# A change to a kernel

A Trainium2 kernel in raw Bass. Each change is traced through the code before it is run; then its result is given, and at the end why.

## The inputs

From the reference program:

~~~python
D_MODEL = 1024
BATCH = 1
SEQ = 256
DEPTH = 2
N_NSA_HEADS = 8
N_NSA_KV = 2
NSA_GROUP = N_NSA_HEADS // N_NSA_KV
N_SB_HEADS = 4
N_FOX_HEADS = 4
HEAD_DIM = D_MODEL // (N_NSA_HEADS + N_SB_HEADS + N_FOX_HEADS)
MIX_WIDTH = (N_NSA_HEADS + N_SB_HEADS + N_FOX_HEADS) * HEAD_DIM
ROPE_DIM = HEAD_DIM // 4
ROPE_THETA = 500000.0
CMP_BLOCK = 32
CMP_STRIDE = 16
CMP_HIDDEN = HEAD_DIM
SEL_BLOCK = 64
SEL_TOPK = 16
WINDOW = 512
Q_BLOCK = 128
SEL_Q_BLOCK = 32
MEM_LEN = 256
N_MEM_HEADS = 4
MEM_HEAD_DIM = 64
D_FF = 2816
CONV_WIDTH = 3
EPS = 1e-6
NSA_Q = N_NSA_HEADS * HEAD_DIM
NSA_KV = N_NSA_KV * HEAD_DIM
NSA_GATES = 3 * N_NSA_HEADS
SB_W = N_SB_HEADS * HEAD_DIM
FOX_W = N_FOX_HEADS * HEAD_DIM
IN_COLS = NSA_Q + 6 * NSA_KV + NSA_GATES + 3 * SB_W + 3 * FOX_W + N_FOX_HEADS
GRID_W = 64
CTX_LEN = 256
N_MIXERS = 2
RET_HEADS = 4
RET_QK_DIM = D_MODEL // RET_HEADS
RET_V_DIM = 2 * D_MODEL // RET_HEADS
RET_CHUNK = 128
DECAY_EXP_FWD = 5.0
DECAY_EXP_BWD = 5.5
def setup_inputs(seed=0):
    out = dict(first_inputs(seed))
    for name, value in second_inputs(seed + 1).items():
        if name != "x":
            out[name + "_2"] = value
    return out
def setup_inputs(seed=0):
    import zlib
    import numpy as np
    out = dict(_drawn_inputs(seed))
    spreads = {}
    factors = {'norm_mix': 3.144,
     'b_forget': 3.522,
     'cmp_pe_k': 8.0,
     'norm_cross': 8.0,
     'norm_mem': 8.0,
     'conv_b': 4.748,
     'norm_mix_2': 3.9,
     'norm_ffn_2': 6.535,
     'final_norm_2': 2.715}
    for name, (base, spread) in spreads.items():
        noise = np.random.default_rng([zlib.crc32(name.encode()), seed]).standard_normal(out[name].shape)
        drawn = base * np.exp(spread * noise) if base else spread * noise
        out[name] = __import__('jax').numpy.asarray(drawn.astype(out[name].dtype))
    for name, factor in factors.items():
        out[name] = (out[name] * factor).astype(out[name].dtype)
    return out
~~~

## The kernel

This version passes the check below. Parts that the changes do not touch are left out, as marked.

~~~python
import numpy as np
from contextlib import ExitStack
import concourse.bass as bass
from concourse import mybir
S = 256
D = 1024
KB = D // 128
DEPTH = 2
DH = 64
D_FF = 2816
FB = D_FF // 128
NC_BLK = 16
# ... lines 13 to 15 left out
EPS = 1e-6
# ... lines 17 to 21 left out
FIRST = ["qkv", "mk", "out", "mq", "mv", "mo", "up", "down"]
# ... lines 23 to 33 left out
def stage_table():
    table, r, p, j = [], 0, 0, 0
    for name, i, n, ada in STAGES:
        steps = n // 2
# ... lines 38 to 45 left out
TABLE, N_STREAM = stage_table()
# ... lines 47 to 55 left out
def _take(n):
    _v[0] += n
    return _v[0] - n
V_MIX = _take(2 * KB)
# ... lines 60 to 66 left out
V_ADAB = _take(2 * 48)
V_MIX2 = _take(2 * KB)
V_FFN2 = _take(2 * KB)
V_CW2 = _take(3 * KB)
V_FINAL = _take(KB)
V_FINAL1 = _take(KB)
NV = _v[0]
# ... lines 74 to 79 stand in the diff
C_NONE = _take(128)
C_MQK = _take(128)
C_MKQ = _take(128)
C_CMP = _take(2 * NC_BLK)
C_BM = _take(8)
C_SUM4 = _take(2 * NC_BLK)
C_SUMG = _take(28)
NCONST = _v[0]
def constants():
# ... lines 89 to 103 left out
        for g in range(2):
            c[:, C_BM + 2 * j + g] = (np.arange(128) // NC_BLK == g * 4 + j) & (np.arange(128) % NC_BLK < N_CMP)
# ... lines 106 to 111 stand in the diff
    ang = inv[:, None] * np.arange(S)[None, :]
    cos, sin = np.ones((64, S)), np.zeros((64, S))
# ... lines 114 to 120 left out
    for half, pos in enumerate((t // 64, t % 64)):
# ... lines 122 to 135 left out
class Chain:
    def __init__(self, eng, sem):
        self.eng, self.sem, self.n, self.i, self.per = eng, sem, 0, None, 0
    def value(self):
        return self.n if self.i is None else self.i * self.per + self.n
    def link(self, ins):
        ins.then_inc(self.sem, 1)
        self.n += 1
        self.eng.wait_ge(self.sem, self.value())
# ... lines 145 to 149 left out
def transformer(nc, xT_d, memT_d, ctxT_d, cond_d, stream_d, vecs_d, const_d, rope1_d, rope2_d, decay_d,
# ... lines 151 to 154 left out
    with ctx:
        def sb(name, shape, dt=F32):
            return ctx.enter_context(nc.sbuf_tensor(name, shape, dt))
        def sem(name):
            return ctx.enter_context(nc.semaphore(name))
# ... lines 160 to 164 left out
        AHs = sb("AH", [128, KB, 2, S + 2], F32R)
        ALs = sb("AL", [128, KB, 2, S + 2], F32R)
        AH, AL = AHs[:, :, :, 0:S], ALs[:, :, :, 0:S]
        scr = sb("scr", [128, 8, S])
        scr1, scr2 = scr[:, 0:4, :], scr[:, 4:8, :]
        rms = sb("rms", [128, S])
        rstd1 = sb("rstd", [128, S + 2])
        rstd = rstd1[:, 0:S]
        rstd_m = sb("rstd_m", [128, S])
        vecs = sb("vecs", [128, NV])
        const = sb("const", [128, NCONST])
# ... lines 176 to 186 left out
        CC = sb("CC", [128, S])
# ... lines 188 to 197 left out
        cvs = sb("cv", [128, 2, S + 2])
        cv = cvs[:, :, 0:S]
        prod = sb("prod", [128, S])
        PcT = prod
        crow = sb("crow", [128, PIECE])
        mod = sb("mod", [128, DEPTH * 48])
        modc = sb("modc", [128, 2 * KB])
        gs = sb("gs", [128, 6, KB])
# ... lines 206 to 208 left out
        def at(name, shape, kb, dt=F32):
            return nc.alloc_sbuf_tensor_at(name, shape, dt, offset=arena_at + kb * 1024)
        P = at("P", [128, 22, S], 0)
        memT = at("memT", [128, KB, S], 48)
        MH = at("MH", [128, KB, S], 0, F32R)
        ML = at("ML", [128, KB, S], 8, F32R)
# ... lines 215 to 224 left out
        us = mk
        Vm = at("Vm", [128, 4, 128], 64)
        swapped = [at("swapped0", [128, 2, S], 66), mq]
# ... lines 228 to 230 left out
        FH = at("FH", [128, FB, S], 0, F32R)
        FL = at("FL", [128, FB, S], 22, F32R)
# ... lines 233 to 238 stand in the diff
        V2L = at("V2L", [128, 4, 512], 48, F32R)
        GL = at("GL", [128, 16, S], 8, F32R)
        GH = at("GH", [128, 16, S], 56, F32R)
        D2 = at("D2", [128, 2, 4 * S], 72)
        rope2 = at("rope2", [128, 4 * S], 56)
        ctxT = at("ctxT", [128, KB, S], 48)
# ... lines 245 to 248 left out
        accs = ctx.enter_context(nc.psum_tensor("accs", [128, 4, 512], F32))
        projs = ctx.enter_context(nc.psum_tensor("projs", [128, 2, 512], F32))
        acc = [accs[:, i, :] for i in range(4)]
        proj = [projs[:, i, :] for i in range(2)]
        ob = [ctx.enter_context(nc.psum_tensor(f"ob{i}", [128, 512], F32)) for i in range(2)]
        misc = ob[1]
# ... lines 255 to 260 stand in the diff
        in_rope1, in_rope2, in_gw, in_w1v, in_w1k, in_w2 = (
            sem(n) for n in ("in_rope1", "in_rope2", "in_gw", "in_w1v", "in_w1k", "in_w2"))
# ... lines 263 to 265 left out
        consumed = sem("consumed")
        wh_ready = sem("wh_ready")
        mm_done = sem("mm_done")
        bank_free = [sem("bank_free0"), sem("bank_free1")]
        sq_ready, sq_used, rms_ready = sem("sq_ready"), sem("sq_used"), sem("rms_ready")
        t_ready, nh_ready, nl_ready = sem("t_ready"), sem("nh_ready"), sem("nl_ready")
        x_ready = sem("x_ready")
# ... lines 273 to 277 left out
        swap_used, cos_done, rope_done = sem("swap_used"), sem("cos_done"), sem("rope_done")
# ... lines 279 to 290 left out
        in_cond, mod_ready, ret_sc, ret_w, ret_o, ret_g, ret_sq, ret_ms, ret_rms, ret_t, ret_h, ret_l = (
            sem(n) for n in ("in_cond", "mod_ready", "ret_sc", "ret_w", "ret_o", "ret_g", "ret_sq", "ret_ms", "ret_rms", "ret_t", "ret_h", "ret_l"))
        y_ready, out_done, ret_v = sem("y_ready"), sem("out_done"), sem("ret_v")
        both_ready = sem("both_ready")
# ... lines 295 to 300 stand in the diff
        ret_wh, ret_wl, ret_vh = sem("ret_wh"), sem("ret_wl"), sem("ret_vh")
        still_ready = sem("still_ready")
# ... lines 303 to 318 left out
        def tiles(un):
            return ((0, 0, 256), (1, 256, 256)) if un["kind"] == "full" else ((0, 0, 128), (1, 128, 256))
# ... lines 321 to 329 stand in the diff
            return scr[:, 4 * (u % 2):4 * (u % 2) + 4, :].rearrange("p (g a) n -> p g (a n)", g=2)
        def mod_of(layer, c):
            return mod[:, 48 * layer + KB * c:48 * layer + KB * c + KB]
        def is_first(step):
            return type(step) is int and step == 0
        def loop(eng, steps, step, chain=None, per=0, peel=0):
            for i in range(peel):
                step(i, False)
            if steps > 1:
                with eng.Fori(peel, steps - 1) as i:
# ... lines 340 to 342 left out
                if chain:
                    chain.leave(steps - 1)
# ... lines 345 to 351 stand in the diff
            sp.dma_start(x[:, 4:8, :], xT_d[:, 4:8, :]).then_inc(in_x2, 16)
            for r in range(RING):
                sp.dma_start(ring[:, r, :], stream_d[r]).then_inc(arrived[r], 16)
                if r == 2:
                    sp.dma_start(vecs[:, V_MIX + KB:], vecs_d[:, V_MIX + KB:]).then_inc(in_vec, 16)
                    sp.dma_start(const[:, early:], const_d[:, early:]).then_inc(in_const, 16)
                if r == 3:
                    sp.dma_start(memT[:], memT_d).then_inc(in_mem, 16)
                if r >= LAG:
                    sp.wait_ge(arrived[r - LAG], 16)
                    sp.sem_inc(loaded, 1)
# ... lines 363 to 383 left out
        def _(act):
# ... lines 385 to 396 left out
            def weights(k, evac=None, per=0, peel=0, before=None, tail=None, after=None, evac_first=False, banks=True, late=None, raw=None):
                st = TABLE[k]
                def step(i, last):
                    if last and raw:
                        split_ahead(TABLE[k + 1]["r0"] + 1)
                        act.wait_ge(mm_done, i * 2 + (st["p0"] + 1))
                        split_both(TABLE[k + 1]["r0"])
                        raw()
                        return
                    if late and is_first(i):
                        late()
                    if late and is_first(i) and not last:
                        for s in range(2):
                            act.wait_ge(mm_done, st["p0"] + s + 1)
                            split(next_piece(st, i, s), s)
                        if evac:
                            evac(0, 0)
                        return
                    for s in range(2):
                        if last and s == 1 and tail:
                            tail()
                        act.wait_ge(mm_done, i * 2 + (st["p0"] + s + 1))
                        if before:
                            before(i, s)
                        if evac and evac_first:
                            evac(i, s)
                        if not last:
                            split(next_piece(st, i, s), s)
                        elif k + 1 < len(TABLE):
                            split(TABLE[k + 1]["r0"] + s, s)
                        if late and evac and s == 0 and type(i) is int and i == 1:
                            evac(0, 1)
                            continue
                        if late and evac and s == 1 and type(i) is int and i == 1:
                            evac(1, 0)
                        if evac and not evac_first:
                            evac(i, s)
                if after:
                    for i in range(st["steps"]):
                        step(i, i + 1 == st["steps"])
                        after(i)
                else:
                    loop(act, st["steps"], step, chain, per, peel)
                if evac and banks:
                    n["q"] += st["steps"]
# ... lines 442 to 444 left out
            def copy_to(dst, scale=1.0):
                def evac(i, s):
                    A(dst(i * 2 + s), proj[s][:, 0:S], ACT.Copy, scale=scale).then_inc(bank_free[s], 1)
# ... lines 448 to 457 left out
            def squares(blocks):
                def go():
                    act.preload_act_table(ACT.Sqrt)
                    for kb in range(KB):
                        x_is(n["x"] + kb // blocks + 1)
                        square(x, n["norm"], kb)
                return go
            def root():
                act.wait_ge(sq_used, 8 * n["norm"] + 8)
                A(rms[:], misc[:, 0:S], ACT.Sqrt, bias=eps, scale=1.0 / D).then_inc(rms_ready, 1)
                n["norm"] += 1
            def raw_high(gain, kb, sel):
                A(high_of(kb, sel), x[:, kb, :], ACT.Copy, scale=gain[:, kb:kb + 1]).then_inc(nh_ready, 1)
            def raw_squares():
                for kb in range(KB):
                    A(scr[:, kb, :], x[:, kb, :], ACT.Square).then_inc(sq_ready, 1)
                act.preload_act_table(ACT.Sqrt)
                act.wait_ge(sq_used, 8 * n["norm"] + 8)
# ... lines 476 to 496 stand in the diff
                A(AH[:, kb, sel, :], scr2[:, kb % 4, :], ACT.Identity,
                  bias=0.0 if shift is None else shift[:, kb:kb + 1]).then_inc(nh_ready, 1)
            def norm(src, shift=None, sel=0, final=False, squared=False, ahead=None, between=None):
                if not squared:
                    for kb in range(KB):
                        square(src, n["norm"], kb)
# ... lines 503 to 570 left out
            for i in range(DEPTH):
                k0 = i * len(FIRST)
                if i == 0:
                    gain = vecs[:, V_MIX:V_MIX + KB]
# ... lines 575 to 693 left out
                def up(step, s):
# ... lines 695 to 703 left out
                    A(cv[:, s, :], us[:, s, :], ACT.Identity, bias=cb, scale=w2).then_inc(tap_ready, 1)
# ... lines 705 to 708 left out
                    if s == 1:
                        act.wait_ge(conv_ready, step * 2 + (n["conv"] + 1))
                        A(cv[:, 0, :], cv[:, 0, :], ACT.Silu).then_inc(silu_ready, 1)
                weights(k0 + 6, up, peel=2, late=raw_root)
                upper(FB - 1, n["pair"] + FB)
                n["pair"] += FB
                n["conv"] += 2 * FB
# ... lines 716 to 723 stand in the diff
                    if s == 0:
                        if is_first(step):
                            act.preload_act_table(ACT.Silu)
                        act.wait_ge(bank_free[0], step + (n["q"] + 2))
                        A(cv[:, 0, :], cv[:, 0, :], ACT.Silu, bias=cvs[:, 0, S:S + 1]).then_inc(silu_ready, 1)
                    else:
                        upper(step, step + (n["pair"] + 1))
                weights(k, swiglu, peel=2, late=raw_root)
                n["pair"] += FB
                if layer == 0:
                    raw_norm(k + 1, gs[:, 2, :], 0, 1, shift=mod_of(1, 0), ready=3)
# ... lines 735 to 763 stand in the diff
            def context(step):
                if step in (0, 1):
# ... lines 766 to 789 stand in the diff
            def decayed_high(h):
                act.wait_ge(ret_w, 2 * h + 2)
                A(W2H[:, h, :, :], scr1, ACT.Copy).then_inc(ret_wh, 1)
            def ret_squares(h):
                act.wait_ge(ret_o, h + 1)
                for b in range(2):
                    A(scr2[:, 2 * b:2 * b + 2, :].rearrange("p a n -> p (a n)"), ob[b][:], ACT.Square).then_inc(ret_sq, 1)
            def ret_root(h):
                act.wait_ge(ret_ms, h + 1)
                A(rms[:], proj[0][:, S:2 * S], ACT.Sqrt, bias=eps, scale=1.0 / (32 * 512)).then_inc(ret_rms, 1)
            def ret_quarters(h):
                act.wait_ge(ret_q, h + 1)
                A(rms[:], proj[0][:, 0:S], ACT.Copy).then_inc(ret_qs, 1)
# ... lines 803 to 856 left out
        def _(dve):
# ... lines 858 to 866 left out
            def bank(step, s):
                return acc[2 + s] if type(step) is int and step == 1 else proj[s]
# ... lines 869 to 891 left out
            def weights(k, evac=None, per=0, peel=False, before=None, gate=None, into_x=False, after=None, raw=None, ahead=None, late=None):
# ... lines 893 to 974 left out
                if evac:
                    n["q"] += st["steps"]
            def lower(step, count):
                dve.wait_ge(fh_ready, count)
                V.tensor_tensor(FL[:, step, :], prod[:], FH[:, step, :].bitcast(F32), ALU.subtract).then_inc(fl2_ready, 1)
            def root(dst=None):
# ... lines 981 to 988 stand in the diff
            def raw_lows(gain, sel, shift=None):
                m = n["split"]
# ... lines 991 to 998 stand in the diff
            def low(m, kb, sel=0, shift=None):
                dve.wait_ge(nh_ready, 8 * m + kb + 1)
                hi = AH[:, kb, sel, :].bitcast(F32)
                if shift is None:
                    V.tensor_tensor(AL[:, kb, sel, :], scr2[:, kb % 4, :], hi, ALU.subtract).then_inc(nl_ready, 1)
                else:
                    V.scalar_tensor_tensor(out=AL[:, kb, sel, :], in0=scr2[:, kb % 4, :], scalar=shift[:, kb:kb + 1],
                                           in1=hi, op0=ALU.add, op1=ALU.subtract).then_inc(nl_ready, 1)
            def norm(src, gain, sel=0, shift=None, final=None):
# ... lines 1008 to 1073 left out
            V.memset(fw[:], 0.0).then_inc(setup_v, 1)
            V.memset(kcmp[:], 0.0).then_inc(setup_v, 1)
            V.memset(rstd1[:, S:S + 2], 1.0).then_inc(setup_v, 1)
# ... lines 1077 to 1082 stand in the diff
                    dve.wait_ge(in_gain, 16)
                    dve.wait_ge(in_x, 16)
                    dve.wait_ge(in_x2, 16)
                    raw_lows(vecs[:, V_MIX:V_MIX + KB], 0)
# ... lines 1087 to 1089 left out
                def sine(part, nb):
                    dve.wait_ge(in_swap[part % 2], 32 * (2 * i + part // 2 + 1))
                    V.tensor_tensor(cv[:, 0:nb, :], swapped[part % 2][:, 0:nb, :],
                                    rope1[:, 1, :].unsqueeze(1).to_broadcast([128, nb, S]), ALU.mult).then_inc(swap_used, 1)
                    dve.wait_ge(swap_used, 4 * i + part + 1)
# ... lines 1095 to 1193 left out
                def up(step, s):
# ... lines 1195 to 1199 left out
                    V.scalar_tensor_tensor(out=cv[:, s, 2:S], in0=us[:, s, 0:S - 2], scalar=vecs[:, bass.ds(j + cw, 1)],
                                           in1=cv[:, s, 2:S], op0=ALU.mult, op1=ALU.add).then_inc(conv_ready, 1)
                    if s == 1:
# ... lines 1203 to 1206 left out
                        V.tensor_tensor(prod[:], cv[:, 0, :], cv[:, 1, :], ALU.mult).then_inc(prod_ready, 1)
                weights(k0 + 6, up, per=2, before=taken, late=root)
# ... lines 1209 to 1211 left out
                n["silu"] += FB
                n["gated"] += FB
# ... lines 1214 to 1248 stand in the diff
                    if s == 1:
                        dve.wait_ge(bank_free[1], step + (n["q"] + 2))
                        dve.wait_ge(silu_ready, step + (n["silu"] + 1))
                        dve.wait_ge(fl2_ready, step + n["gated"])
                        V.scalar_tensor_tensor(out=prod[:], in0=cv[:, 1, :], scalar=cvs[:, 1, S:S + 1], in1=cv[:, 0, :],
                                               op0=ALU.add, op1=ALU.mult).then_inc(prod_ready, 1)
# ... lines 1255 to 1261 left out
                if layer == 0:
                    weights(k + 1, gate=mod_of(layer, 5), into_x=True, raw=(gs[:, 2, :], 0, mod_of(1, 0)), ahead=lambda: modulations(2))
                else:
# ... lines 1265 to 1306 stand in the diff
                if h:
                    dve.wait_ge(ret_wl, h)
                for b in range(2):
                    V.tensor_tensor(scr1[:, 2 * b:2 * b + 2, :].rearrange("p a n -> p (a n)"), proj[b],
                                    D2[:, h % 2, 512 * b:512 * b + 512], ALU.mult).then_inc(ret_w, 1)
            def decayed_low(h):
                dve.wait_ge(ret_wh, h + 1)
                V.tensor_tensor(W2L, scr1, W2H[:, h, :, :].bitcast(F32), ALU.subtract).then_inc(ret_wl, 1)
# ... lines 1315 to 1407 left out
        def _(pool):
# ... lines 1409 to 1419 left out
            for i in range(DEPTH):
                def compressed_rows(which, blk, out):
                    pe0 = V_PE + (2 * i + which) * CMP_L
                    for g in range(2):
                        own = slice(64 * g, 64 * g + 64)
                        src = P[own, blk, :].rearrange("p (n r) -> p r n", r=16)
# ... lines 1426 to 1464 left out
            rot = 0
# ... lines 1466 to 1477 left out
        def _(pe):
            T = nc.tensor
            n = dict(norm=0, split=0, raw=0, q=0, u=0, soft=0, o=0, bank=0)
            def mm(out, lhsT, rhs, start, stop):
                return T.matmul(out, lhsT, rhs, start=start, stop=stop, skip_group_check=True)
            def turn_over(count, bank=ob[0]):
                for _ in range(count):
                    mm(bank[:], still[:, 0:128], still[:], True, True)
# ... lines 1486 to 1489 left out
            def sum_squares(kb, bank=misc):
                pe.wait_ge(sq_ready, 8 * n["norm"] + kb + 1)
                mm(bank[:, 0:S], ones, scr1[:, kb % 4, :], kb == 0, kb == KB - 1).then_inc(sq_used, 1)
            def norm(split=True):
                n["split"] += split
                for kb in range(KB):
# ... lines 1496 to 1506 stand in the diff
                normed = 8 * (n["split"] - 1)
                def step(i, banks=proj, ago=0):
                    for s in range(2):
                        pe.wait_ge(wh_ready, i * 2 + (st["p0"] + s + 1))
                        if banks is proj:
                            pe.wait_ge(bank_free[s], i + (q - ago))
# ... lines 1513 to 1515 left out
                        pe.wait_ge(consumed, piece_place(st, i, s) + 1)
# ... lines 1517 to 1535 left out
                def raw_step():
# ... lines 1537 to 1547 left out
                    else:
                        for kb in range(KB):
                            pe.wait_ge(nh_ready, normed + kb + 1)
                            for s in range(2):
                                mm(proj[s][:, 0:w], upper(0, kb) if s == 0 else WX[:, 128 * kb:128 * kb + 128], hi(kb), kb == 0, False)
                    for kb in range(KB):
# ... lines 1554 to 1567 stand in the diff
                    n["raw"] += 1
                alone = min(3, st["steps"]) if raw else 1 if st["ada"] or fresh else 0
                if raw:
                    raw_step()
                elif fresh:
# ... lines 1573 to 1592 left out
            def add(k, hi, lo, after_first=None, until=None):
                st = TABLE[k]
                def half(t):
# ... lines 1596 to 1648 left out
            def attend(units, before=None, fill=0, between=None, free=None):
# ... lines 1650 to 1681 left out
                def turn(v):
                    u, un = u0 + v, units[v]
                    prob = prob_of(u)
                    if un["kind"] == "stick":
                        pe.wait_ge(cut_ready, sum(w["kind"] == "stick" for w in units[:v + 1]) + n["stick"])
                        for g in range(2):
                            bank, sp = scores_of(u)[:, g, :], prob[:, g, :]
# ... lines 1689 to 1691 left out
                        for g in range(2):
                            bank = scores_of(u)[:, g, :]
# ... lines 1694 to 1705 left out
                def values(v):
                    u, un = u0 + v, units[v]
                    bank = ob[(n["o"]) % 2]
# ... lines 1709 to 1746 left out
            X = lambda buf: (lambda kb: buf[:, kb, 0, :])
# ... lines 1748 to 1750 left out
            for i in range(DEPTH):
                k0 = i * len(FIRST)
# ... lines 1753 to 1878 left out
                pe.wait_ge(bank_free[0], n["q"] + 1)
                pe.wait_ge(bank_free[1], n["q"] + 1)
                attend(units_memory(), between=memory_values)
                pe.wait_ge(ol_ready, n["o"])
                add(k0 + 5, lambda s0, s: AH[:, s0 * 2 + s, 0, :], lambda s0, s: AL[:, s0 * 2 + s, 0, :])
                make(k0 + 6, M(AH), M(AL), raw=True)
                add_gated(k0 + 7, FB * i, FB)
            K = DEPTH * len(FIRST)
# ... lines 1887 to 1907 stand in the diff
                if h == 0:
                    for s in range(2):
                        pe.wait_ge(bank_free[s], n["q"] + 1)
                    pe.wait_ge(rope_done, 4 * DEPTH + 8)
# ... lines 1912 to 1997 left out
    kb, nb = w.shape[0] // 128, w.shape[1] // 128
# ... lines 1999 to 2045 left out
    for at, (name, i, n, per_step) in enumerate(STAGES):
# ... lines 2047 to 2049 left out
        for step in range(st["steps"]):
# ... lines 2051 to 2056 left out
    for at, name in ((V_MIX, "norm_mix"), (V_CROSS, "norm_cross"), (V_MEM, "norm_mem"), (V_FFN, "norm_ffn"),
                     (V_CW, "conv_w"), (V_CB, "conv_b"), (V_ADAB, "ada_b_2"),
                     (V_MIX2, "norm_mix_2"), (V_FFN2, "norm_ffn_2"), (V_CW2, "conv_w_2")):
# ... lines 2060 to 2063 left out
        for which, name in ((0, "cmp_pe_k"), (1, "cmp_pe_v")):
# ... lines 2065 to 2089 left out
~~~

## The check

Each version is built for the chip and then run in the instruction-level simulator with its race detector on. The run must end, and the outputs must be finite and agree with the reference within bounds. A version can fail by a data race, a semaphore race, a deadlock, NaN or inf, wrong values, a read of memory that it has not written, or a refusal by the build. The simulator fills memory that was never written with NaN and refuses most reads of bytes that still belong to an earlier tile.

## Change 1, to the kernel above

~~~diff
--- before.py
+++ after.py
@@ -74,6 +74,7 @@
 _v[0] = 0
 C_ONES = _take(128)
 C_EPS = _take(1)
+C_EPS2 = _take(1)
 C_ID = _take(128)
 C_TRI = _take(128)
 C_NTRI = _take(128)
@@ -106,6 +107,7 @@
     c[:, C_SUM4:C_SUM4 + 2 * NC_BLK] = p % (2 * NC_BLK) == np.arange(2 * NC_BLK)[None, :]
     c[:, C_SUMG:C_SUMG + 28] = p % 32 == np.arange(28)[None, :]
     c[:, C_EPS] = EPS
+    c[:, C_EPS2] = EPS * EPS
     return c
 def rope_first():
     inv = 500000.0 ** (-np.arange(8, dtype=np.float64) / 8)
@@ -233,6 +235,9 @@
         Q2 = at("Q2", [128, 8, S], 0)
         G2 = at("G2", [128, 16, S], 8)
         K2 = at("K2", [128, 8, 2 * S], 24)
+        RH = at("RH", [128, KB, S + 2], 24, F32R)
+        RL = at("RL", [128, KB, S + 2], 33, F32R)
+        g2e = at("g2e", [128, KB, 32], 44)
         W2H = at("W2H", [128, RET_HEADS, 4, S], 24, F32R)
         W2L = WX[:].rearrange("p (a n) -> p a n", a=4)
         V2H = at("V2H", [128, 4, 512], 40, F32R)
@@ -255,6 +260,7 @@
         ident = const[:, C_ID:C_ID + 128]
         ones = const[:, C_ONES:C_ONES + 128]
         eps = const[:, C_EPS:C_EPS + 1]
+        eps2 = const[:, C_EPS2:C_EPS2 + 1]
         in_gain = sem("in_gain")
         in_x, in_x2, in_mem, in_vec, in_ones, in_const, in_ctx = (
             sem(n) for n in ("in_x", "in_x2", "in_mem", "in_vec", "in_ones", "in_const", "in_ctx"))
@@ -295,6 +301,7 @@
         sum_ready, ms_done, gl_ready, gate_sum, conv_ready = (
             sem(n) for n in ("sum_ready", "ms_done", "gl_ready", "gate_sum", "conv_ready"))
         bank_done = sem("bank_done")
+        sq2_used, sum2_ready, ms2_done, q_ready = sem("sq2_used"), sem("sum2_ready"), sem("ms2_done"), sem("q_ready")
         end_sum, end_diag, end_rstd = sem("end_sum"), sem("end_diag"), sem("end_rstd")
         vm_ready = sem("vm_ready")
         ret_q, ret_qs = sem("ret_q"), sem("ret_qs")
@@ -321,9 +328,11 @@
         def scores_of(u):
             return accs[:, 2 - 2 * (u % 2):4 - 2 * (u % 2), :]
         def high_of(kb, sel):
-            return MH[:, kb, :] if sel == 2 else AH[:, kb, sel, :]
+            return MH[:, kb, :] if sel == 2 else RH[:, kb, 0:S] if sel == 3 else AH[:, kb, sel, :]
         def low_of(kb, sel):
-            return ML[:, kb, :] if sel == 2 else AL[:, kb, sel, :]
+            return ML[:, kb, :] if sel == 2 else RL[:, kb, 0:S] if sel == 3 else AL[:, kb, sel, :]
+        def shifts_of(sel):
+            return (RH[:, :, S:S + 2], RL[:, :, S:S + 2]) if sel == 3 else (AHs[:, :, 0, S:S + 2], ALs[:, :, 0, S:S + 2])
         def turned_of(u, un):
             return scores_of(u) if un["kind"] == "full" else projs
         def prob_of(u):
@@ -345,7 +354,7 @@
             step(steps - 1, True)
         @block.sync
         def _(sp):
-            early = C_EPS + 1
+            early = C_EPS2 + 1
             sp.dma_start(const[:, 0:early], const_d[:, 0:early]).then_inc(in_ones, 16)
             sp.dma_start(vecs[:, V_MIX:V_MIX + KB], vecs_d[:, V_MIX:V_MIX + KB]).then_inc(in_gain, 16)
             sp.dma_start(x[:, 0:4, :], xT_d[:, 0:4, :]).then_inc(in_x, 16)
@@ -476,21 +485,24 @@
                 A(rms[:], misc[:, 0:S], ACT.Copy).then_inc(sum_ready, 1)
                 n["norm"] += 1
                 n["split"] += 1
-            def raw_root():
+            def raw_root(guard=eps):
                 act.wait_ge(ms_done, n["raw"] + 1)
-                A(rms[:], misc[:, S:2 * S], ACT.Sqrt, bias=eps, scale=1.0 / (32 * D)).then_inc(rms_ready, 1)
+                A(rms[:], misc[:, S:2 * S], ACT.Sqrt, bias=guard, scale=1.0 / (32 * D)).then_inc(rms_ready, 1)
                 n["raw"] += 1
             def raw_norm(k, gain, sel, blocks, shift=None, ready=None, after=None):
                 def begin():
                     if ready:
                         act.wait_ge(mod_ready, ready)
                     if shift is not None:
-                        A(AHs[:, :, 0, S:S + 2], shift.unsqueeze(2).to_broadcast([128, KB, 2]), ACT.Copy)
+                        A(shifts_of(sel)[0], shift.unsqueeze(2).to_broadcast([128, KB, 2]), ACT.Copy)
                     for kb in range(KB):
                         act.wait_ge(x_ready, n["x"] + kb // blocks + 1)
                         raw_high(gain, kb, sel)
                     n["x"] += KB // blocks
                     raw_squares()
+                    if sel == 3:
+                        act.wait_ge(sq2_used, 8)
+                        A(rstd_m[:], ob[0][:, 0:S], ACT.Copy).then_inc(sum2_ready, 1)
                 weights(k, raw=begin, after=after)
             def high(m, kb, shift=None, sel=0):
                 act.wait_ge(t_ready, 8 * m + kb + 1)
@@ -716,8 +728,7 @@
                 if i == 0:
                     raw_norm(k0 + 7, vecs[:, V_MIX + KB:V_MIX + 2 * KB], 0, 2)
                 else:
-                    weights(k0 + 7, tail=squares(2))
-                    n["x"] += 4
+                    raw_norm(k0 + 7, gs[:, 5, :], 3, 2, shift=mod_of(0, 0), ready=1)
             K = DEPTH * len(FIRST)
             def second_ffn(k, layer):
                 def swiglu(step, s):
@@ -735,29 +746,13 @@
                 else:
                     weights(k + 1, tail=last_squares)
                     n["x"] += 8
-            def gained_square(kb):
-                act.wait_ge(sq_used, 8 * n["norm"] + kb + 5)
-                A(scr1[:, kb % 4, :], x[:, kb, :], ACT.Square, scale=vecs[:, V_FINAL1 + kb:V_FINAL1 + kb + 1]).then_inc(sq_ready, 1)
-            for kb in range(4):
-                gained_square(kb)
-            act.wait_ge(sq_used, 8 * n["norm"] + 8)
-            A(rms[:], misc[:, 0:S], ACT.Sqrt, bias=eps, scale=1.0 / D).then_inc(rms_ready, 1)
-            for kb in range(4, KB):
-                gained_square(kb)
-            n["norm"] += 1
-            act.wait_ge(both_ready, 1)
-            A(rms[:], prod[:], ACT.Sqrt, bias=eps, scale=1.0 / D).then_inc(rms_ready, 1)
-            n["norm"] += 1
-            act.wait_ge(mod_ready, 1)
-            for kb in range(KB):
-                high(n["scaled"], kb, shift=mod_of(0, 0))
-            n["split"] += 1
-            n["scaled"] += 1
-            n["x"] += 8
             def swap(rot, steps):
                 what, h = (Q2, K2)[rot // 4], rot % 4
-                for s in range(2):
-                    act.wait_ge(bank_free[s], n["q"] + steps + 1)
+                if rot < 4:
+                    act.wait_ge(q_ready, 2 * rot + 2)
+                else:
+                    for s in range(2):
+                        act.wait_ge(bank_free[s], n["q"] + steps + 1)
                 act.wait_ge(swap_used, 4 * DEPTH + rot - 1)
                 for dst, src in ((0, 64), (64, 0)):
                     act.dma_start(swapped[rot % 2][dst:dst + 64, :, :], what[src:src + 64, 2 * h:2 * h + 2, 0:S]).then_inc(in_swap[rot % 2], 16)
@@ -766,24 +761,32 @@
                     act.wait_ge(in_ctx, 16)
                     for kb in range(4 * step, 4 * step + 4):
                         square(ctxT, n["norm"], kb)
+                if step == 1:
+                    act.wait_ge(ms2_done, 1)
+                    A(prod[:], ob[0][:, S:2 * S], ACT.Sqrt, bias=eps, scale=1.0 / (32 * D)).then_inc(rms_ready, 1)
                 if step == 3:
                     root()
-                if step in (5, 7):
-                    for kb in range(2 * step - 10, 2 * step - 6):
-                        high(n["scaled"], kb, shift=modc[:, 0:8], sel=1)
+                if 2 <= step <= 5:
+                    for kb in (2 * step - 4, 2 * step - 3):
+                        high(n["scaled"], kb, shift=mod_of(0, 0))
+                if 7 <= step <= 10:
+                    for kb in (2 * step - 14, 2 * step - 13):
+                        high(n["scaled"] + 1, kb, shift=modc[:, 0:8], sel=1)
             def queries(i, s):
-                A(Q2[:, i * 2 + s, :], proj[s][:, 0:S], ACT.Copy).then_inc(bank_free[s], 1)
+                act.wait_ge(bank_free[s], n["q"] + i + 2)
+                A(Q2[:, i * 2 + s, :], cvs[:, s, 0:S], ACT.Identity, bias=cvs[:, s, S:S + 1]).then_inc(q_ready, 1)
                 if s == 0 and i:
                     swap(i - 1, i)
-            weights(K, queries, after=context)
+            weights(K, queries, after=context, late=lambda: raw_root(eps2))
             def gate(i, s):
-                A(G2[:, i * 2 + s, :], proj[s][:, 0:S], ACT.Silu).then_inc(bank_free[s], 1)
+                act.wait_ge(bank_free[s], n["q"] + i + 2)
+                A(G2[:, i * 2 + s, :], cvs[:, s, 0:S], ACT.Silu, bias=cvs[:, s, S:S + 1]).then_inc(q_ready, 1)
                 if s == 0 and i == 0:
                     swap(3, 0)
             act.preload_act_table(ACT.Silu)
             weights(K + 1, gate, after=lambda step: context(4 + step))
-            n["split"] += 1
-            n["scaled"] += 1
+            n["split"] += 2
+            n["scaled"] += 2
             def keys(i, s):
                 A(K2[:, i * 2 + s, :], proj[s][:], ACT.Copy, scale=256 ** -0.5).then_inc(bank_free[s], 1)
             weights(K + 2, keys, after=lambda step: swap(4 + step, step + 1))
@@ -981,8 +984,8 @@
                 dve.wait_ge(rms_ready, n["norm"] + 1)
                 chain.link(V.reciprocal((dst or rstd)[:], rms[:]))
                 n["norm"] += 1
-            def scaled(m, src, gain, kb, by):
-                if kb >= 4:
+            def scaled(m, src, gain, kb, by, again=False):
+                if kb >= 4 or again:
                     dve.wait_ge(nl_ready, 8 * m + kb - 3)
                 V.scalar_tensor_tensor(out=scr2[:, kb % 4, :], in0=src[:, kb, :], scalar=gain[:, kb:kb + 1], in1=by[:],
                                        op0=ALU.mult, op1=ALU.mult).then_inc(t_ready, 1)
@@ -991,8 +994,8 @@
                 for kb in range(KB):
                     dve.wait_ge(nh_ready, 8 * m + kb + 1)
                     if kb == 0 and shift is not None:
-                        V.tensor_tensor(ALs[:, :, 0, S:S + 2], shift.unsqueeze(2).to_broadcast([128, KB, 2]),
-                                        AHs[:, :, 0, S:S + 2].bitcast(F32), ALU.subtract)
+                        V.tensor_tensor(shifts_of(sel)[1], shift.unsqueeze(2).to_broadcast([128, KB, 2]),
+                                        shifts_of(sel)[0].bitcast(F32), ALU.subtract)
                     V.scalar_tensor_tensor(out=low_of(kb, sel), in0=x[:, kb, :], scalar=gain[:, kb:kb + 1],
                                            in1=high_of(kb, sel).bitcast(F32), op0=ALU.mult, op1=ALU.subtract).then_inc(nl_ready, 1)
                 n["split"] += 1
@@ -1077,6 +1080,24 @@
             dve.wait_ge(setup_v, 3)
             dve.sem_inc(bank_free[0], 1)
             dve.sem_inc(bank_free[1], 1)
+            def biased(j0, j1):
+                chain.link(V.tensor_tensor(mod[:, j0:j1], mod[:, j0:j1], vecs[:, V_ADAB + j0:V_ADAB + j1], ALU.add))
+            def modulations(part):
+                dve.wait_ge(consumed, TABLE[DEPTH * len(FIRST) + (0, 4, 7)[part]]["r0"])
+                biased((0, 16, 48)[part], (16, 48, 96)[part])
+                scales = [[(0, mod_of(0, 1), V_MIX2), (4, modc[:, 8:16], V_MIX2)],
+                          [(1, mod_of(0, 4), V_FFN2)],
+                          [(2, mod_of(1, 1), V_MIX2 + KB), (3, mod_of(1, 4), V_FFN2 + KB)]][part]
+                for c, scale, gain in scales:
+                    chain.link(V.scalar_tensor_tensor(out=gs[:, c, :], in0=scale, scalar=1.0, in1=vecs[:, gain:gain + KB],
+                                                      op0=ALU.add, op1=ALU.mult))
+                dve.sem_inc(mod_ready, 1)
+            def first_modulations():
+                modulations(0)
+                chain.link(V.tensor_tensor(gs[:, 5, :], gs[:, 0, :], vecs[:, V_FINAL1:V_FINAL1 + KB], ALU.mult))
+                gain = vecs[:, V_FINAL1:V_FINAL1 + KB].unsqueeze(2).to_broadcast([128, KB, 32])
+                chain.link(V.tensor_tensor(g2e[:], gain, gain, ALU.mult))
+                chain.link(V.tensor_scalar(g2e[:], g2e[:], EPS, None, ALU.add))
             for i in range(DEPTH):
                 k0 = i * len(FIRST)
                 if i == 0:
@@ -1214,35 +1235,9 @@
                 if i == 0:
                     weights(k0 + 7, into_x=True, raw=(vecs[:, V_MIX + KB:V_MIX + 2 * KB], 0))
                 else:
-                    weights(k0 + 7, into_x=True)
+                    weights(k0 + 7, into_x=True, raw=(gs[:, 5, :], 3, mod_of(0, 0)), ahead=first_modulations)
             K = DEPTH * len(FIRST)
             chain.link(V.tensor_tensor(modc[:], modc[:], vecs[:, V_ADAB:V_ADAB + 16], ALU.add))
-            def biased(j0, j1):
-                chain.link(V.tensor_tensor(mod[:, j0:j1], mod[:, j0:j1], vecs[:, V_ADAB + j0:V_ADAB + j1], ALU.add))
-            def modulations(part):
-                dve.wait_ge(consumed, TABLE[K + (0, 4, 7)[part]]["r0"])
-                biased((0, 16, 48)[part], (16, 48, 96)[part])
-                scales = [[(0, mod_of(0, 1), V_MIX2), (4, modc[:, 8:16], V_MIX2)],
-                          [(1, mod_of(0, 4), V_FFN2)],
-                          [(2, mod_of(1, 1), V_MIX2 + KB), (3, mod_of(1, 4), V_FFN2 + KB)]][part]
-                for c, scale, gain in scales:
-                    chain.link(V.scalar_tensor_tensor(out=gs[:, c, :], in0=scale, scalar=1.0, in1=vecs[:, gain:gain + KB],
-                                                      op0=ALU.add, op1=ALU.mult))
-                dve.sem_inc(mod_ready, 1)
-            modulations(0)
-            chain.link(V.tensor_tensor(gs[:, 5, :], gs[:, 0, :], vecs[:, V_FINAL1:V_FINAL1 + KB], ALU.mult))
-            root()
-            chain.link(V.tensor_tensor(rstd_m[:], rstd[:], rstd[:], ALU.mult))
-            dve.wait_ge(sq_used, 8 * n["norm"] + 8)
-            V.tensor_tensor(prod[:], ob[0][:, 0:S], rstd_m[:], ALU.mult).then_inc(both_ready, 1)
-            root(rstd_m)
-            chain.link(V.tensor_tensor(rstd_m[:], rstd_m[:], rstd[:], ALU.mult))
-            for kb in range(KB):
-                scaled(n["split"], x, gs[:, 5, :], kb, rstd_m)
-                if kb:
-                    low(n["split"], kb - 1, shift=mod_of(0, 0))
-            low(n["split"], KB - 1, shift=mod_of(0, 0))
-            n["split"] += 1
             def second_ffn(k, layer):
                 def product(step, s):
                     V.tensor_tensor(cvs[:, s, :], bank(step, s)[:, 0:S + 2], rstd1[:], ALU.mult).then_inc(bank_free[s], 1)
@@ -1265,42 +1260,64 @@
                     weights(k + 1, gate=mod_of(layer, 5), into_x=True)
             def sine(rot):
                 dve.wait_ge(in_swap[rot % 2], 32 * 2 * DEPTH + 32 * (rot // 2 + 1))
-                V.tensor_tensor(cv[:], swapped[rot % 2][:], rope2[:, 2 * S:4 * S].rearrange("p (a n) -> p a n", a=2), ALU.mult).then_inc(swap_used, 1)
+                V.tensor_tensor(us[:], swapped[rot % 2][:], rope2[:, 2 * S:4 * S].rearrange("p (a n) -> p a n", a=2), ALU.mult).then_inc(swap_used, 1)
                 dve.wait_ge(swap_used, 4 * DEPTH + rot + 1)
             def turned_by(rot):
                 what, h = (Q2, K2)[rot // 4], rot % 4
                 dve.wait_ge(cos_done, 4 * DEPTH + rot + 1)
-                V.tensor_tensor(what[:, 2 * h:2 * h + 2, 0:S], what[:, 2 * h:2 * h + 2, 0:S], cv[:], ALU.add).then_inc(rope_done, 1)
+                V.tensor_tensor(what[:, 2 * h:2 * h + 2, 0:S], what[:, 2 * h:2 * h + 2, 0:S], us[:], ALU.add).then_inc(rope_done, 1)
                 dve.wait_ge(rope_done, 4 * DEPTH + rot + 1)
             def context(step):
                 if step == 0:
                     dve.wait_ge(in_rope2, 16)
-                    for kb in range(KB):
-                        V.scalar_tensor_tensor(out=x[:, kb, :], in0=x[:, kb, :], scalar=vecs[:, V_FINAL1 + kb:V_FINAL1 + kb + 1], in1=rstd[:],
-                                               op0=ALU.mult, op1=ALU.mult).then_inc(x_ready, 1)
-                    n["x"] += KB
+                    dve.wait_ge(sq2_used, 8)
                 if 3 <= step <= 6:
                     turned_by(step - 3)
                 if 2 <= step <= 5:
                     sine(step - 2)
-                if step == 3:
+                if 3 <= step <= 6:
+                    for kb in (2 * step - 6, 2 * step - 5):
+                        low(n["split"], kb, shift=mod_of(0, 0))
+                if step == 1:
+                    dve.wait_ge(rms_ready, n["norm"] + 1)
+                    chain.link(V.reciprocal(CC[:], prod[:]))
+                    n["norm"] += 1
+                if 1 <= step <= 4:
+                    for kb in (2 * step - 2, 2 * step - 1):
+                        scaled(n["split"], x, gs[:, 5, :], kb, rstd)
+                if step == 5:
                     root(rstd_m)
                     dve.wait_ge(in_ctx, 16)
-                if step in (6, 8):
-                    for kb in range(2 * step - 12, 2 * step - 8):
-                        low(n["split"], kb, sel=1, shift=modc[:, 0:8])
-                if step in (4, 6):
-                    for kb in range(2 * step - 8, 2 * step - 4):
-                        scaled(n["split"], ctxT, gs[:, 4, :], kb, rstd_m)
-            weights(K, after=context)
-            weights(K + 1, after=lambda step: context(4 + step))
-            n["split"] += 1
+                if 8 <= step <= 11:
+                    for kb in (2 * step - 16, 2 * step - 15):
+                        low(n["split"] + 1, kb, sel=1, shift=modc[:, 0:8])
+                if 6 <= step <= 9:
+                    for kb in (2 * step - 12, 2 * step - 11):
+                        scaled(n["split"] + 1, ctxT, gs[:, 4, :], kb, rstd_m, again=True)
+                if 7 <= step <= 10:
+                    for kb in (2 * step - 14, 2 * step - 13):
+                        V.scalar_tensor_tensor(out=x[:, kb, :], in0=x[:, kb, :], scalar=vecs[:, V_FINAL1 + kb:V_FINAL1 + kb + 1], in1=CC[:],
+                                               op0=ALU.mult, op1=ALU.mult).then_inc(x_ready, 1)
+                    n["x"] += 2
+            def raw_evac(stage):
+                def evac(i, s):
+                    j = (0, 8)[stage] + 2 * i + s
+                    if j >= 2:
+                        dve.wait_ge(q_ready, j - 1)
+                    source = bank(i, s) if stage == 0 else proj[s]
+                    V.tensor_tensor(cvs[:, s, :], source[:, 0:S + 2], rstd1[:], ALU.mult).then_inc(bank_free[s], 1)
+                return evac
+            weights(K, before=raw_evac(0), after=context, late=root)
+            n["q"] += 4
+            weights(K + 1, before=raw_evac(1), after=lambda step: context(4 + step))
+            n["q"] += 8
+            n["split"] += 2
             def keys(step):
                 if step >= 1:
                     sine(step + 3)
                     turned_by(step + 3)
             weights(K + 2, after=keys)
-            n["q"] += 4 + 8 + 4
+            n["q"] += 4
             def decayed(h):
                 dve.wait_ge(ret_sc, h + 1)
                 dve.wait_ge(in_decay[h % 2], 16 * (h // 2 + 1))
@@ -1496,11 +1513,15 @@
                     sum_squares(kb)
                 turn_over(14)
                 n["norm"] += 1
-            def summed(half):
+            def summed(half, gains=None):
                 pe.wait_ge(sq_ready, 8 * n["norm"] + 4 * half + 4)
                 for c in range(4):
-                    mm(misc[32 * c:32 * c + 32, 0:S], ones[:, 0:32], scr[:, 4 * half + c, :], half == 0, half == 1).then_inc(sq_used, 1)
-            def make(k, hi, lo, w=S, fresh=False, after=None, raw=False):
+                    by = ones[:, 0:32] if gains is None else gains[:, 4 * half + c, :]
+                    mm(misc[32 * c:32 * c + 32, 0:S], by, scr[:, 4 * half + c, :], half == 0, half == 1).then_inc(sq_used, 1)
+                if gains is not None:
+                    for c in range(4):
+                        mm(ob[0][32 * c:32 * c + 32, 0:S], ones[:, 0:32], scr[:, 4 * half + c, :], half == 0, half == 1).then_inc(sq2_used, 1)
+            def make(k, hi, lo, w=S, fresh=False, after=None, raw=False, gains=None):
                 st = TABLE[k]
                 q = n["q"] + 1
                 n["split"] += raw
@@ -1554,14 +1575,17 @@
                         pe.wait_ge(nl_ready, normed + kb + 1)
                         for s in range(2):
                             mm(proj[s][:, 0:w], upper(0, kb) if s == 0 else WX[:, 128 * kb:128 * kb + 128], lo(kb), False, False)
-                    summed(0)
-                    summed(1)
+                    summed(0, gains)
+                    summed(1, gains)
                     for s in range(2):
                         pe.wait_ge(consumed, piece_place(st, 0, s) + 1)
                         for kb in range(KB):
                             if s == 0 and kb == 5:
                                 pe.wait_ge(sum_ready, n["raw"] + 1)
                                 mm(misc[:, S:2 * S], ones, rms[:], True, True).then_inc(ms_done, 1)
+                            if gains is not None and s == 1 and kb == 5:
+                                pe.wait_ge(sum2_ready, 1)
+                                mm(ob[0][:, S:2 * S], ones, rstd_m[:], True, True).then_inc(ms2_done, 1)
                             ins = mm(proj[s][:, 0:w], lower(s, kb), hi(kb), False, kb == KB - 1)
                         ins.then_inc(mm_done, 1)
                     n["norm"] += 1
@@ -1887,21 +1911,16 @@
             def second_ffn(k, gated):
                 make(k, XS(AHs), XS(ALs), S + 2, raw=True)
                 add_gated(k + 1, gated - FB, FB)
-            for bank in (misc, ob[0]):
-                for kb in range(KB):
-                    sum_squares(kb, bank)
-                n["norm"] += 1
-            n["split"] += 1
-            turn_over(18, acc[3])
             def context(step):
                 if step in (1, 2):
                     for kb in range(4 * step - 4, 4 * step):
                         sum_squares(kb)
                 if step == 2:
                     n["norm"] += 1
-            make(K, X(AH), X(AL), fresh=True, after=context)
-            make(K + 1, X(AH), X(AL), after=lambda step: context(4 + step))
-            n["split"] += 1
+            RX = lambda buf: (lambda kb: buf[:, kb, :])
+            make(K, RX(RH), RX(RL), S + 2, raw=True, after=context, gains=g2e)
+            make(K + 1, RX(RH), RX(RL), S + 2, after=lambda step: context(4 + step))
+            n["split"] += 2
             pe.wait_ge(nl_ready, 8 * n["split"])
             make(K + 2, XM(AH), XM(AL), 2 * S)
             def ret_scores(h):
~~~

### Trace

1. Hunks in order.
- Constants: new column C_EPS2, holding EPS squared; `early` grows to include it.
- Arena: RH at 24 KiB, RL at 33, g2e at 44; `eps2`; semaphores sq2_used, sum2_ready, ms2_done, q_ready.
- `high_of`, `low_of`, `shifts_of` learn sel 3.
- ACT: `raw_root(guard)`; `raw_norm` copies ob[0] into rstd_m for sel 3. The layer-1 down stage becomes `raw_norm(k0 + 7, gs[:, 5, :], 3, 2, ...)`. The `gained_square` block goes, with its `n["x"] += 8`. `swap`, `context`, `queries` and `gate` are recast around cvs and q_ready.
- DVE: `scaled(again)`; `modulations` moves up and runs as `ahead`; the norm block goes; `sine` uses us; `context` is respread; `raw_evac` is added.
- PE: `summed(gains)` also fills ob[0]; stages K and K+1 read RH and RL at width S + 2.

2. Algebra. The old rstd_m was r1/sqrt(r1²·m2 + eps), with m1 and m2 the means of x² and g²x². That equals 1/sqrt(m2 + eps·m1 + eps²). g2e is g² + EPS and the guard is EPS². The scale 1/(32·D) matches 32 replicated rows per quarter. This closes.

3. Arena bytes. RH is 8·258·4 = 8256 B, so 24 to 32.06 KiB. RL spans 33 to 41.06 and g2e 44 to 45. FL spans 22 to 44, so RH and RL lie over FL[2] to the head of FL[19]. Could ACT write RH while the down stage still reads FL? `raw_high` waits x_ready, which follows an accumulated bank. The order of the last PE steps is in left-out lines (`add`), so this stays undecided. K2 at 24 to 40 is written only from K+2's products, and TensorE matmuls complete in program order (the Trainium skill's TensorE page), so RH and RL reads are over by then. The place of `us = mk` is left out.

4. Constants reach ACT with `ones`, under in_ones, since `early = C_EPS2 + 1`. g2e and gs[5] are chain-linked on DVE inside the `ahead` call. mod_ready is raised before gs[5] is written; does ACT read gs[5] too early? `raw_high` also waits `x_ready >= n["x"] + 1`. Whether that increment comes after `ahead` is in left-out lines.

5. New PSUM use. `summed` writes ob[0][:, 0:S] with start on half 0 and continues on half 1, each c in its own quadrant. Then `mm(ob[0][:, S:2 * S], ones, rstd_m[:], True, True)` clears the bank's bits, after accumulation is over and after `pe.wait_ge(sum2_ready, 1)`. That also orders ACT's read of ob[0] before the PE write. ACT reads the result after ms2_done. This closes on the printed lines.

6. scr reuse. ACT waits `sq2_used >= 8` before it squares ctxT into scr1. DVE waits the same in context(0) before `scaled` fills scr2 in context(1). Closed.

7. rms_ready order on ACT: raw_root (late), prod in context(1), root in context(3). On DVE: root late, CC in context(1), rstd_m in context(5). The three match.

8. cvs handshake. DVE item j waits `q_ready >= j - 1`, meaning items 0 to j-2 were read. ACT's order is (0,0), then (0,1) during step 1, then (1,0), (1,1). For j = 3 DVE needs q_ready 2, which ACT gives at step 1, s = 0, after an mm_done that PE can reach. For j = 15 the wait is 14. ACT waits bank_free[s] at n["q"] + i + 2, the value after DVE's i-th release given the initial 1. swap(0) waits q_ready 2 after three queries were issued, and swap(3) waits 8 after gate(0,0). No cycle.

9. Splits. Scaled x blocks: 0,1 at context 1 up to 6,7 at context 4. ACT highs: contexts 2 to 5. Lows: contexts 3 to 6, placed before `scaled` in the same call. At context 3, kb = 4 waits nl_ready +1, raised by low(0) just above. Context blocks: scaled 6 to 9, high 7 to 10, low 8 to 11; the last step of K+1 is context 11. With `again`, kb = 0 waits 8(m)+8-3 = +5, which frees the slot of kb 4. Closed.

10. modc. Before the change, `chain.link(V.tensor_tensor(modc[:], modc[:], vecs[...], ALU.add))` ran before `modulations(0)`. Now `weights(k0 + 7, ..., ahead=first_modulations)` stands above that line, so `(4, modc[:, 8:16], V_MIX2)` forms gs[:, 4, :] from modc without ada_b_2. The context rows then get a scale that lacks its bias. How far that moves the output depends on the size of ada_b_2, which is not printed.

11. x_ready. DVE raises it in the layer-1 down stage (4 times, as ACT's old `n["x"] += 4` counted) and in the rescale `V.scalar_tensor_tensor(out=x[:, kb, :], ...).then_inc(x_ready, 1)`. The rescale is now at contexts 7 to 10, two blocks each, so 8 increments; DVE counts them with `n["x"] += 2` four times. Does ACT count them too? Old ACT: 4 for the down stage, then `n["x"] += 8`. New ACT: raw_norm adds `KB // blocks` = 8 // 2 = 4, and the 8 is deleted. The lines that replace it end with only `n["split"] += 2` and `n["scaled"] += 2`. ACT's n["x"] stays 8 below the true count.

12. Where that bites. Call the true count before the retention output stage X; ACT holds X - 8. Whichever later `raw_norm` waits next asks `act.wait_ge(x_ready, n["x"] + kb // blocks + 1)`, so at most X - 8 + 8 = X for kb = 7 with blocks 1. The rescale alone has raised it to X. ACT passes without any increment from the stage whose x it needs.

13. Is there another edge? Under `raw` the last step does `act.wait_ge(mm_done, i * 2 + (st["p0"] + 1))`, splits weights, then calls raw(). That wait covers matmuls only, not DVE's addition into x. The other waits of this last step ahead of its reads of x are mod_ready and those of the earlier splits. DVE's `raw_lows` waits nh_ready, which is the opposite direction. Thus ACT's `A(high_of(kb, sel), x[:, kb, :], ...)` and `A(scr[:, kb, :], x[:, kb, :], ACT.Square)` read x unordered with DVE's write of the last blocks. The deficit stays for later stages, since both sides add equally from there.

14. Forecast. The 8 lost counts on ACT make an unordered read of x against DVE's residual update on every schedule. The race detector should report it before any output is compared. The unbiased context scale of step 10 ranks second, as wrong values at the end. The FL overlay of step 3 and the gs[5] order of step 4 remain open, and would be a data race as well.

Verdict before the run: it fails with a data race (chance of passing: 4 in 100).

### Result

The version failed with a data race.

~~~text
RaceCondition: Single-core race (core 0)
READ(x) without proper synchronization with prior op WRITE(x) which is DVE instruction #1214, but this READ is only synchronized with DVE instructions through #1212.
Prior Instruction I-4653 : DVE TensorScalarPtr wait:S[bank_done]>=25 out=[dt.float32@x_set:[[2048, 128], [1, 256]]] in=[dt.float32@accs_set:[[2048, 128], [1, 256]], dt.float32@mod_set+16:[[96, 128], [1, 1]], dt.float32@x_set:[[2048, 128], [1, 256]]] op0=AluOpType.mult reverse0=False op1=AluOpType.add reverse1=False apply_transpose=False is_tensor_scalar_addr=False is_scalar_tensor_tensor=True is_tensor_tensor_scan=False negate_second_output=False  update:S[x_ready]++1
Current Instruction I-1972 : ACT Activation wait:S[x_ready]>=25 out=[dt.float32r@AH_set:[[4128, 128], [1, 256]]] in=[dt.float32@x_set:[[2048, 128], [1, 256]], 0, dt.float32@gs_set+8:[[48, 128], [1, 1]], 0] func=ActivationFunctionType.Copy  update:S[nh_ready]++1
~~~

## Trying a fix

Step 11 found this. ACT instruction I-1972 waits `x_ready>=25`, which is 24 + 1, while the eight rescale increments put the right wait at 33. The prior write, I-4653, is a DVE update of x. The repair restores the ACT count of 8. The patch also moves the `modc` bias of step 10 ahead of `gs[:, 4, :]`.

~~~diff
--- before.py
+++ after.py
@@ -788,4 +788,5 @@
             n["split"] += 2
             n["scaled"] += 2
+            n["x"] += KB
             def keys(i, s):
                 A(K2[:, i * 2 + s, :], proj[s][:], ACT.Copy, scale=256 ** -0.5).then_inc(bank_free[s], 1)
@@ -1094,4 +1095,6 @@
                 dve.sem_inc(mod_ready, 1)
             def first_modulations():
+                dve.wait_ge(consumed, TABLE[DEPTH * len(FIRST)]["r0"])
+                chain.link(V.tensor_tensor(modc[:], modc[:], vecs[:, V_ADAB:V_ADAB + 16], ALU.add))
                 modulations(0)
                 chain.link(V.tensor_tensor(gs[:, 5, :], gs[:, 0, :], vecs[:, V_FINAL1:V_FINAL1 + KB], ALU.mult))
@@ -1238,5 +1241,4 @@
                     weights(k0 + 7, into_x=True, raw=(gs[:, 5, :], 3, mod_of(0, 0)), ahead=first_modulations)
             K = DEPTH * len(FIRST)
-            chain.link(V.tensor_tensor(modc[:], modc[:], vecs[:, V_ADAB:V_ADAB + 16], ALU.add))
             def second_ffn(k, layer):
                 def product(step, s):
~~~

The first wait of `raw_norm` with `gs[:, 1, :]` becomes 33, so it needs an increment from the retention output, and later stages keep the same total as DVE. The moved bias follows the very wait that `modulations(0)` performs, so it adds no new blocking. The risks are left-out writes of `modc` after `ahead`, and a later left-out wait that relied on DVE's norm count, which now grows by three against two on TensorE. Passing is the likelier outcome. Chance of passing: 75 in 100.

The patched version passed the check.

The run confirms the race is gone and that no other checked fault shows; it was not run on a chip. The count is a cure. The added `consumed` wait stands before the bias, while the equal wait that opens `modulations(0)` comes after it, so that later wait does not guard the bias. Whether the bias needs the guard rests on left-out lines, those that write `modc`. No run tested the `modc` move alone.

## Why change 1 failed

For the first `raw_norm` after the rescale, the case turns on where a wait for at least a count is set: `act.wait_ge(x_ready, n["x"] + kb // blocks + 1)` orders only the increments up to that value, whatever stage raised them. This comes from the code's counting. Before the change ACT's `n["x"] += 8` matched the eight rescale increments, so the wait could be met only by the retention output's own addition into x. The change deleted that line and kept the eight increments, so the rescale alone can meet the wait.

A chip would be exposed too: the Trainium skill's architecture overview says the engines run in parallel and order only through semaphores, so ACT can read the old x (not run).

The trace in hindsight. The forecast was right. Steps 11 and 12 decided it.

Step 13 names only "DVE's write of the last blocks"; the reported pair is on block 0, `x_set` with no offset.

Step 10's second fault follows from the printed order. The patched version does not have it: the bias now stands in `first_modulations` before `modulations(0)`. What the fault alone would do to the values is not run.

Steps 3 and 4 rested on left-out lines. The patched version keeps the RH overlay and raises `mod_ready` before gs[5], so the check accepts both; for the chip that settles nothing.

To carry over. When a change adds, deletes or moves code that raises a semaphore or steps a per-engine software count of it, recount every engine's copy against all increments still issued, and compare the next wait with the value already reached.
